# Two transformer layers with masked attention and a product-key expert feed-forward

A Trainium2 kernel in raw Bass, and a series of changes to it. Each change is traced through the code, then its result is given.

The kernel runs two layers over 256 tokens, each a normed attention block followed by a normed product-key feed-forward, with a separate instruction stream per engine. The sync engine loads weights through a ring of `R` = 4 slots, numbered in load order; ACT and DVE split each chunk into high and low parts, PE multiplies three partial products, and `used` counts the chunks that PE has finished. Attention handles 32 heads (16 heads by two query blocks) in a pipeline: PE scores, DVE adds the negated bias and finds the minimum, ACT exponentiates, DVE normalises, PE transposes, ACT copies to `pT`, PE multiplies by the values. Much of the working data lies in column ranges of one SBUF tensor, `big`, which later phases and the other layer reuse. Counting semaphores, many of them kept per layer in `S`, order the handovers.

## The inputs

The reference program's inputs, by name, type and shape:

~~~text
x: float32 [1, 256, 1024]
t5_bias: float32 [32, 8]
norm_mix: float32 [2, 1024]
norm_ffn: float32 [2, 1024]
ev_w_in: float32 [1, 1024, 1440]
ev_w_out: float32 [1, 1024, 1024]
mla_g_cq: float32 [1, 384]
mla_w_uq: float32 [1, 384, 8, 96]
mla_g_ckv: float32 [1, 256]
mla_w_ukv: float32 [1, 256, 8, 128]
mla_g_q: float32 [1, 96]
mla_g_k: float32 [1, 96]
swa_g_q: float32 [1, 64]
swa_g_k: float32 [1, 64]
swa_sinks: float32 [1, 8]
od_w_in: float32 [1, 1024, 3072]
od_w_out: float32 [1, 1024, 1024]
ca_g_q: float32 [1, 64]
ca_g_k: float32 [1, 64]
ca_rel_bias: float32 [1, 16, 320]
peer_w_query: float32 [2, 1024, 8, 2, 128]
peer_sub_keys: float32 [2, 8, 2, 128, 128]
peer_u: float32 [2, 16384, 1024]
peer_v: float32 [2, 16384, 1024]
~~~

## The kernel

This version passes the check below. Parts that the changes do not touch are left out, as marked.

~~~python
import concourse.bass as bass
import numpy as np
from concourse import mybir
from concourse.alu_op_type import AluOpType as ALU
from contextlib import ExitStack
F32 = mybir.dt.float32
F32R = mybir.dt.float32r
BF16 = mybir.dt.bfloat16
U32 = mybir.dt.uint32
ACT = mybir.ActivationFunctionType
AX = mybir.AxisListType
P = 128
D = 1024
T = 256
B = T // P
DC = D // P
DEPTH = 2
CHUNK = 64
EPS = 1e-6
BIG_NEG = -1e30
MLA_H, MLA_NOPE, MLA_ROPE, MLA_V = 8, 64, 32, 64
MLA_QK = MLA_NOPE + MLA_ROPE
QR, KVR = 384, 256
LAT = QR + KVR
SWA_H, SWA_KV, HD = 8, 2, 64
SWA_COL = LAT + MLA_ROPE
SWA_V_COL = SWA_COL + (SWA_H + SWA_KV) * HD
EVEN_IN = SWA_V_COL + SWA_KV * HD
T5_BUCKETS, T5_MAX = 32, 128
CA_H = 16
REL = 320
REL0 = 256
NK = 128
PH, TOPK = 8, 16
SLOTS = PH * TOPK
R = 4
SCRATCH_I2 = 88
GATE_GROUP = 24
TURN_GROUP = 28
WIN = {0: 12, 1: 24}
STREAM = {}
# ... lines 42 to 48 left out
C_COS, C_SIN, C_IOTA, C_IDENT, C_HALF, C_END = 0, 32, 64, 192, 320, 384
G_MIX, G_FFN, G_CQ, G_CKV, G_SQ, G_SK, G_CAQ, G_CAK, G_END = 0, 16, 32, 35, 37, 38, 39, 40, 41
# ... lines 51 to 69 left out
def trunk(nc, io, out, t5_scratch):
    ctx = ExitStack()
    with ctx:
        def sb(name, shape, dt=F32):
            return ctx.enter_context(nc.sbuf_tensor(name, shape, dt))
        def sb_shared(name, shape, twin, twin_shape, twin_dt):
            tensor = sb(name, shape, F32 if twin_dt is F32R else F32R)
            place = nc.sbuf_base - 4 * int(np.prod(shape[1:]))
            return tensor, nc.alloc_sbuf_tensor_at(twin, twin_shape, twin_dt, offset=place)
        def sem(name):
            return ctx.enter_context(nc.semaphore(name))
# ... lines 81 to 100 left out
        ps = ctx.enter_context(nc.psum_tensor("ps", [P, 8, 512], F32))
# ... lines 102 to 105 left out
        def view(at, size, parts=P):
            return big[0:parts, at:at + size]
# ... lines 108 to 122 left out
        S = {(la, n): sem(f"{n}_{la}") for la in range(DEPTH) for n in (
            "squares", "meansq", "invrms", "normed", "transposed", "gained", "split_hi", "split_lo",
            "bias_clear", "bias_in", "bias_neg", "proj_ready", "qk_turned", "qk_ready", "scores",
            "biased", "exped", "summed", "p_normed", "p_turned", "p_ready", "heads_done",
            "keys_in", "unit_out", "score_banks", "scores_kept", "search_done", "gate_exp",
            "gates_ready", "slots_turned", "slots_ready", "onehots", "l_ready", "r_ready", "g_ready",
# ... lines 129 to 135 left out
        def link(eng, s, ins):
            counts[s.name] = counts.get(s.name, 0) + 1
            ins.then_inc(s, 1)
            eng.wait_ge(s, counts[s.name])
        def source(layer, name, i):
            return io[f"{name}{layer}"][i]
        WIDTH = {(0, "in"): 960, (0, "uq"): 768}
        def width(layer, name):
            return WIDTH.get((layer, name), 1024)
        def lower_first(eng, *values):
            for v in values:
                eng.lower_val(v)
        def load(sp, layer, name, i):
            k = STREAM[layer, name] + i
            w = width(layer, name)
            if k >= R:
                sp.wait_ge(used, k - R + 1)
            sp.dma_start(ring[:, k % R, 0:w], source(layer, name, i)).then_inc(ring_full[k % R], 16)
        def load_loop(sp, layer, name):
            k0 = STREAM[layer, name]
            with sp.Fori(0, NK // R) as g:
                for j in range(R):
                    src = source(layer, name, g * R + j)
                    freed = g * R + (k0 + j - R + 1)
                    lower_first(sp, src.offset * 4, freed)
                    sp.wait_ge(used, freed)
                    sp.dma_start(ring[:, (k0 + j) % R, :], src).then_inc(ring_full[(k0 + j) % R], 16)
        def split_hi(act, k0, i, w=1024):
            g, j = i if isinstance(i, tuple) else (i // R, i % R)
            slot, turn = (k0 + j) % R, (k0 + j) // R
            act.wait_ge(ring_full[slot], (g + turn + 1) * 16)
            nc.scalar.activation(w_hi[:, slot, 0:w], ring[:, slot, 0:w], ACT.Copy).then_inc(hi_ready, 1)
        def split_lo(dve, k0, i, w=1024):
            g, j = i if isinstance(i, tuple) else (i // R, i % R)
            slot = (k0 + j) % R
            dve.wait_ge(hi_ready, g * R + (k0 + j + 1))
            nc.vector.tensor_tensor(w_lo[:, slot, 0:w], ring[:, slot, 0:w],
                                    w_hi[:, slot, 0:w].bitcast(F32), ALU.subtract).then_inc(lo_ready, 1)
        def product(acc, lhs, rhs, start, stop):
            nc.tensor.matmul(acc, lhs[0], rhs[0], start=start, stop=False)
            nc.tensor.matmul(acc, lhs[0], rhs[1], start=False, stop=False)
            return nc.tensor.matmul(acc, lhs[1], rhs[0], start=False, stop=stop)
        def acts(c, b):
            return h_hi[:, c, b * P:(b + 1) * P], h_lo[:, c, b * P:(b + 1) * P]
        def acts_wide(c):
            return h_hi[:, c, :], h_lo[:, c, :]
        def weights(k, a, n):
            return w_hi[:, k % R, a:a + n], w_lo[:, k % R, a:a + n]
        def acc_bank(b, n):
            return 4 + 2 * b + n
        def norm_base(which):
            return 2 if which else 0
        def ahead(la, which):
            name = "wq" if which else "in"
            return [(STREAM[la, name], i, width(la, name)) for i in range(R)]
        def norm_act(act, la, which):
# ... lines 192 to 204 left out
            for q in range(4):
                act.wait_ge(S[la, "gained"], 2 * n + q + 1)
                b, half = divmod(q, 2)
                src = view(4096 + q * 512, 512).rearrange("p (c t) -> p c t", c=4)
                nc.scalar.activation(h_hi[:, 4 * half:4 * half + 4, b * P:(b + 1) * P], src,
                                     ACT.Copy).then_inc(S[la, "split_hi"], 1)
        def norm_pool(pool, la, which):
            n = norm_base(which)
            pool.wait_ge(S[la, "meansq"], n // 2 + 1)
            nc.gpsimd.tensor_tensor(rstd[:, 0:B], stat[:, 0:B], const[:, C_HALF:C_HALF + B],
                                    ALU.pow).then_inc(S[la, "invrms"], 1)
        def norm_dve(dve, la, which):
# ... lines 217 to 221 left out
                split_lo(dve, *chunk)
            dve.wait_ge(S[la, "invrms"], n // 2 + 1)
            for b in range(B):
                nc.vector.tensor_scalar(view(2048 + b * D, D), x[:, b, :], rstd[:, b:b + 1], None,
                                        ALU.mult).then_inc(S[la, "normed"], 1)
            for chunk in ahead(la, which)[2:]:
                split_lo(dve, *chunk)
            g0 = (G_FFN if which else G_MIX) + DC * la
            for q in range(4):
                half = q % 2
                dve.wait_ge(S[la, "transposed"], 2 * n + q + 1)
                nc.vector.tensor_tensor(
                    view(4096 + q * 512, 512).rearrange("p (c t) -> p c t", c=4),
                    ps[:, q, :].rearrange("p (c t) -> p c t", c=4),
                    gain[:, g0 + 4 * half:g0 + 4 * half + 4].unsqueeze(2).to_broadcast([P, 4, P]),
                    ALU.mult).then_inc(S[la, "gained"], 1)
            for q in range(4):
                b, half = divmod(q, 2)
                dve.wait_ge(S[la, "split_hi"], 4 * n + q + 1)
                src = view(4096 + q * 512, 512).rearrange("p (c t) -> p c t", c=4)
                at = (slice(None), slice(4 * half, 4 * half + 4), slice(b * P, (b + 1) * P))
                nc.vector.tensor_tensor(h_lo[at], src, h_hi[at].bitcast(F32),
                                        ALU.subtract).then_inc(S[la, "split_lo"], 1)
        def norm_pe(pe, la, which):
            n = norm_base(which)
            for b in range(B):
                pe.wait_ge(S[la, "normed"], n + b + 1)
                for c in range(DC):
                    m = nc.tensor.transpose(ps[:, 2 * b + c // 4, (c % 4) * P:(c % 4 + 1) * P],
                                            view(2048 + b * D + c * P, P), ident)
                    if c % 4 == 3:
                        m.then_inc(S[la, "transposed"], 1)
            pe.wait_ge(S[la, "split_lo"], 4 * n + 4)
        PROJ = 0
        KV = PROJ + B * EVEN_IN
        QK = KV + B * 1024
        LATN = QK
        SWAN = QK + B * 16 * MLA_QK
        SWAD = SWAN + B * 10 * HD
        QKT = SWAD + B * 4 * HD
        SQT = QKT + 16 * T
        SKT = SQT + 4 * T
        MASK = SKT + 2 * T
        EBIAS = MASK + T
        EP = EBIAS + 8 * 3 * P
        ESQ = EP
        PCOLS = 2 * P + 1
        LATG = EP + 3200
        EPT = EP + 32 * PCOLS
        OQK = 0
        OV = OQK + B * 2048
        OQKT = OV + B * 1024
        OBIAS = OQKT + 16 * T
        OP = OBIAS + 16 * 3 * P
        OSQ = OP
        OPT = OP + 32 * PCOLS
        assert EPT + 4 * T <= NK * T and OPT + 4 * T <= NK * T
        proj = view(PROJ, B * EVEN_IN).rearrange("p (b n) -> p b n", b=B)
        kv = view(KV, B * 1024).rearrange("p (b n) -> p b n", b=B)
        qk = view(QK, B * 16 * MLA_QK).rearrange("p (r d) -> p r d", d=MLA_QK)
        swan = view(SWAN, B * 10 * HD).rearrange("p (b h d) -> p b h d", b=B, d=HD)
        swad = view(SWAD, B * 4 * HD).rearrange("p (b h d) -> p b h d", b=B, d=HD)
        latn = view(LATN, B * LAT).rearrange("p (b n) -> p b n", b=B)
        latg = view(LATG, 5 * T).rearrange("p (c t) -> p c t", c=5)
        qkT = view(QKT, 16 * T, MLA_QK).rearrange("p (r t) -> p r t", r=16)
        sqT = view(SQT, 4 * T).rearrange("p (r t) -> p r t", r=4)
        skT = view(SKT, 2 * T).rearrange("p (r t) -> p r t", r=2)
        oqk = view(OQK, B * 2048).rearrange("p (b n) -> p b n", b=B)
        ov = view(OV, B * 1024).rearrange("p (b n) -> p b n", b=B)
        oqkT = view(OQKT, 16 * T).rearrange("p (r t) -> p r t", r=16)
        T5_AT = EPT + 4 * T
        t5 = view(T5_AT, SWA_H, T5_BUCKETS)
        t5_hot = view(T5_AT + SWA_H, REL, T5_BUCKETS)
        t5_spread = view(T5_AT + SWA_H + REL, SWA_H * CHUNK, T5_BUCKETS).rearrange("p (h r) -> p h r", h=SWA_H)
        t5_rows = view(T5_AT + SWA_H + REL + SWA_H * CHUNK, SWA_H * REL, CHUNK).rearrange("p (h j) -> p h j", h=SWA_H)
        assert T5_AT + SWA_H + REL + SWA_H * CHUNK + SWA_H * REL <= NK * T
        def bias_tile(la, b, heads=None):
            h = SWA_H if la == 0 else CA_H
            at = (EBIAS if la == 0 else OBIAS) + b * h * P
            return view(at, h * (b + 1) * P).rearrange("p (h k) -> p h k", h=h)
        def bias_dmas(sp, la):
            h = SWA_H if la == 0 else CA_H
            table = t5_scratch if la == 0 else io["rel"]
            for c in range(T // CHUNK):
                first = max(0, c - 2) if la == 0 else 0
                keys = (c + 1 - first) * CHUNK
                q0 = (c % 2) * CHUNK
                src = bass.AP(tensor=table.tensor, offset=REL0 - (c - first) * CHUNK,
                              ap=[[h * REL - 1, CHUNK], [REL, h], [1, keys]])
                sp.dma_start(bias_tile(la, c // 2)[q0:q0 + CHUNK, :, first * CHUNK:(c + 1) * CHUNK],
                             src).then_inc(S[la, "bias_in"], 16)
        class Head:
            def __init__(self, la, i):
                self.b, self.keys = i % 2, (i % 2 + 1) * P
                self.h = h = i // 2
                b, nk = self.b, self.keys
                qs = slice(b * P, (b + 1) * P)
                self.sink = None
                if la == 1:
                    r = slice(64 * (h % 2), 64 * (h % 2) + 64)
                    self.q, self.k = oqkT[r, h // 2, qs], oqkT[r, 8 + h // 2, 0:nk]
                    self.bias = bias_tile(1, b)[:, h, :]
                    self.v = [ov[:, kb, h * HD:(h + 1) * HD] for kb in range(b + 1)]
                elif h < MLA_H:
                    self.q, self.k = qkT[:, h, qs], qkT[:, 8 + h, 0:nk]
                    self.bias = view(MASK + T - nk, nk)
                    self.v = [kv[:, kb, h * 128 + 64:h * 128 + 128] for kb in range(b + 1)]
                else:
                    s = h - MLA_H
                    r = slice(64 * (s % 2), 64 * (s % 2) + 64)
                    g = s // (SWA_H // SWA_KV)
                    self.q, self.k = sqT[r, s // 2, qs], skT[r, g, 0:nk]
                    self.bias = bias_tile(0, b)[:, s, :]
                    self.sink = nsink[:, s:s + 1]
                    c = SWA_V_COL + g * HD
                    self.v = [proj[:, kb, c:c + HD] for kb in range(b + 1)]
                self.p_at = (EP if la == 0 else OP) + i * PCOLS
                self.p = view(self.p_at, nk)
                self.p_sink = view(self.p_at, nk + (1 if self.sink is not None else 0))
                self.pT = view((EPT if la == 0 else OPT) + (i % 4) * T, nk)
                self.nmax = small[:, i:i + 1]
                self.sum = small[:, 64 + i:65 + i]
                self.inv = small[:, 128 + i:129 + i]
        NI = 2 * CA_H
        def heads_pe(pe, la):
            pe.wait_ge(S[la, "qk_ready"], 8)
            if la == 0:
                pe.wait_ge(S0["swa_ready"], 3)
            for i in range(NI + 3):
                if i < NI:
                    hd = Head(la, i)
                    if i >= 2:
                        pe.wait_ge(S[la, "biased"], i - 1)
                    nc.tensor.matmul(ps[:, i % 2, 0:hd.keys], hd.q, hd.k, start=True,
                                     stop=True).then_inc(S[la, "scores"], 1)
                if 2 <= i < NI + 2:
                    j = i - 2
                    hd = Head(la, j)
                    pe.wait_ge(S[la, "p_normed"], j + 1)
                    if j >= 2:
                        pe.wait_ge(S[la, "p_ready"], j - 1)
                    for kb in range(hd.b + 1):
                        m = nc.tensor.transpose(ps[:, 2 + j % 2, kb * P:(kb + 1) * P],
                                                hd.p[:, kb * P:(kb + 1) * P], ident)
                    m.then_inc(S[la, "p_turned"], 1)
                if i >= 3:
                    j = i - 3
                    hd = Head(la, j)
                    pe.wait_ge(S[la, "p_ready"], j + 1)
                    r = 64 * (hd.h % 2)
                    chunk = hd.h // 2
                    o = ps[r:r + 64, 4 + chunk // 2, (chunk % 2) * T + hd.b * P:(chunk % 2) * T + (hd.b + 1) * P]
                    for kb in range(hd.b + 1):
                        m = nc.tensor.matmul(o, hd.v[kb], hd.pT[:, kb * P:(kb + 1) * P],
                                             start=kb == 0, stop=kb == hd.b)
                    m.then_inc(S[la, "heads_done"], 1)
        def heads_dve(dve, la):
            dve.wait_ge(S[la, "bias_neg"], 1)
            for i in range(NI + 1):
                if i < NI:
                    hd = Head(la, i)
                    dve.wait_ge(S[la, "scores"], i + 1)
                    if hd.sink is not None:
                        nc.vector.tensor_copy(view(hd.p_at + hd.keys, 1), hd.sink)
                    nc.vector.tensor_tensor_reduce(
                        out=hd.p, in0=ps[:, i % 2, 0:hd.keys], in1=hd.bias, scale=1.0,
                        scalar=hd.sink if hd.sink is not None else 3e38, op0=ALU.add, op1=ALU.min,
                        accum_out=hd.nmax).then_inc(S[la, "biased"], 1)
                if i >= 1:
                    hd = Head(la, i - 1)
                    dve.wait_ge(S[la, "exped"], i)
                    nc.vector.reciprocal(hd.inv, hd.sum).then_inc(S[la, "summed"], 1)
                    dve.wait_ge(S[la, "summed"], i)
                    nc.vector.tensor_scalar(hd.p, hd.p, hd.inv, None,
                                            ALU.mult).then_inc(S[la, "p_normed"], 1)
            for q in range(4):
                dve.wait_ge(S[la, "split_hi"], 4 + q + 1)
                at = (slice(None), slice(2 * q, 2 * q + 2))
                nc.vector.tensor_tensor(h_lo[at], ps[:, 4 + q, :].rearrange("p (c t) -> p c t", c=2),
                                        h_hi[at].bitcast(F32), ALU.subtract).then_inc(S[la, "split_lo"], 1)
        def heads_act(act, la):
            for i in range(NI + 2):
                if i < NI:
                    hd = Head(la, i)
                    act.wait_ge(S[la, "biased"], i + 1)
                    nc.scalar.activation(hd.p_sink, hd.p_sink, ACT.Exp, bias=hd.nmax, scale=-1.0,
                                         accum_out=hd.sum).then_inc(S[la, "exped"], 1)
                if i >= 2:
                    j = i - 2
                    hd = Head(la, j)
                    act.wait_ge(S[la, "p_turned"], j + 1)
                    if j >= 4:
                        act.wait_ge(S[la, "heads_done"], j - 3)
                    nc.scalar.activation(hd.pT, ps[:, 2 + j % 2, 0:hd.keys],
                                         ACT.Copy).then_inc(S[la, "p_ready"], 1)
            for q in range(4):
                act.wait_ge(S[la, "heads_done"], 8 * (q + 1))
                nc.scalar.activation(h_hi[:, 2 * q:2 * q + 2, :],
                                     ps[:, 4 + q, :].rearrange("p (c t) -> p c t", c=2),
                                     ACT.Copy).then_inc(S[la, "split_hi"], 1)
        def in_pe(pe, la):
            k0 = STREAM[la, "in"]
            w = 480 if la == 0 else 512
            per = 4
            for i in range(WIN[la]):
                n, cc = divmod(i, per)
                pe.wait_ge(lo_ready, k0 + i + 1)
                if cc == 0 and n >= 2:
                    pe.wait_ge(S[la, "proj_ready"], 2 * (n - 1))
                for c2 in range(2):
                    for b in range(B):
                        m = product(ps[:, 4 + 2 * (n % 2) + b, 0:w], acts(2 * cc + c2, b),
                                    weights(k0 + i, c2 * w, w), start=cc == 0 and c2 == 0,
                                    stop=cc == per - 1 and c2 == 1)
                m.then_inc(used, 1)
        def wide_pe(pe, la, name, n_chunks, w, acts_at=0):
            k0 = STREAM[la, name]
            for c in range(n_chunks):
                pe.wait_ge(lo_ready, k0 + c + 1)
                for b in range(B):
                    for n in range(2):
                        m = product(ps[:, acc_bank(b, n), 0:w], acts(acts_at + c, b),
                                    weights(k0 + c, n * w, w), start=c == 0, stop=c == n_chunks - 1)
                m.then_inc(used, 1)
        def even_act(act):
            la = 0
            k0 = STREAM[0, "in"]
            for i in range(WIN[0] + 2):
                if R <= i < WIN[0]:
                    split_hi(act, k0, i, 960)
                if i >= 5 and i % 4 == 1:
                    n = i // 4 - 1
                    act.wait_ge(used, k0 + i - 1)
                    for b in range(B):
                        nc.scalar.activation(proj[:, b, n * 480:(n + 1) * 480],
                                             ps[:, 4 + 2 * (n % 2) + b, 0:480],
                                             ACT.Copy).then_inc(S[la, "proj_ready"], 1)
            act.wait_ge(S[la, "proj_ready"], 6)
            sq = view(ESQ, 2 * B * LAT).rearrange("p (s b n) -> p s b n", s=2, b=B)
            for s, c in enumerate((0, SWA_COL)):
                nc.scalar.activation(sq[:, s], proj[:, :, c:c + LAT], ACT.Square).then_inc(S0["lat_sq"], 1)
            for c in range(3):
                split_hi(act, STREAM[0, "uq"], c, 768)
            split_hi(act, STREAM[0, "ukv"], 0)
            act.wait_ge(S0["lat_gained"], 3)
            nc.scalar.activation(h_hi[:, 0:5, :], latg, ACT.Copy).then_inc(S0["lat_hi"], 1)
            for name, n_chunks, w, done in (("uq", 3, 384, "q_out"), ("ukv", 2, 512, "kv_out")):
                k0 = STREAM[0, name]
                if name == "ukv":
# ... lines 471 to 493 left out
        def even_pool(pool):
            pool.wait_ge(S0["lat_ms"], 1)
            nc.gpsimd.tensor_tensor(rstd[:, 0:24], stat[:, 0:24], const[:, C_HALF:C_HALF + 24],
                                    ALU.pow).then_inc(S0["lat_rstd"], 1)
            pool.wait_ge(S0["qk_ms"], 1)
            nc.gpsimd.tensor_tensor(rstd[:, 24:56], stat[:, 24:56], const[:, C_HALF:C_HALF + 32],
                                    ALU.pow).then_inc(S0["qk_rstd"], 1)
        def even_dve(dve):
# ... lines 502 to 576 left out
            link(dve, dve_link, last)
            half = MLA_ROPE // 2
            x1 = qk[:, :, MLA_NOPE:MLA_NOPE + half].rearrange("p (b r) f -> p b r f", b=B)
            x2 = qk[:, :, MLA_NOPE + half:].rearrange("p (b r) f -> p b r f", b=B)
            tmp = [view(ESQ + n * 512, 512).rearrange("p (b r f) -> p b r f", b=B, r=16) for n in range(4)]
            cs = [v.unsqueeze(2).to_broadcast([P, B, 16, half]) for v in (cos, sin)]
            nc.vector.tensor_tensor(tmp[0], x1, cs[0], ALU.mult)
            nc.vector.tensor_tensor(tmp[1], x2, cs[1], ALU.mult)
# ... lines 585 to 590 left out
        def even_pe(pe):
            in_pe(pe, 0)
            for b in range(B):
                pe.wait_ge(S0["lat_normed"], b + 1)
                for c in range(4):
                    m = nc.tensor.transpose(ps[:, b, c * P:(c + 1) * P], latn[:, b, c * P:(c + 1) * P], ident)
                m.then_inc(S0["lat_turned"], 1)
            for b in range(B):
                m = nc.tensor.transpose(ps[:, 2, b * P:(b + 1) * P], latn[:, b, 4 * P:5 * P], ident)
            m.then_inc(S0["lat_turned"], 1)
            pe.wait_ge(S0["lat_lo"], 1)
# ... lines 602 to 606 left out
            for b in range(B):
                for c in range(4):
                    m = nc.tensor.transpose(ps[:, 4 + b, c * P:(c + 1) * P],
                                            swan[:, b, 2 * c:2 * c + 2, :].rearrange("p h d -> p (h d)"), ident)
                m.then_inc(S0["swa_turned"], 1)
            for g in range(2):
                for b in range(B):
                    m = nc.tensor.transpose(ps[:, 6, g * T + b * P:g * T + (b + 1) * P],
                                            swad[:, b, 2 * g:2 * g + 2, :].rearrange("p h d -> p (h d)"), ident)
            m.then_inc(S0["swa_turned"], 1)
            pe.wait_ge(S0["qk_normed"], 3)
            for g in range(8):
# ... lines 619 to 621 left out
                for r in range(4):
                    m = nc.tensor.transpose(ps[0:MLA_QK, g, r * P:(r + 1) * P],
                                            qk[:, b * 16 + 4 * quad + r, :], ident)
                m.then_inc(S[0, "qk_turned"], 1)
# ... lines 626 to 639 left out
        def odd_pool(pool):
            pool.wait_ge(head_ms, 1)
            nc.gpsimd.tensor_tensor(rstd[:, 0:64], stat[:, 0:64], const[:, C_HALF:C_HALF + 64],
                                    ALU.pow).then_inc(head_rstd, 1)
# ... lines 644 to 667 left out
        def copy_odd(eng, where, g):
            b, quad = divmod(g, 4)
            eng.wait_ge(S[1, "qk_turned"], g + 1)
            dst = oqkT[:, 4 * quad:4 * quad + 4, b * P:(b + 1) * P]
            src = ps[:, g, :].rearrange("p (r t) -> p r t", r=4)
            gcol = gain[:, G_CAQ + quad // 2:G_CAQ + quad // 2 + 1]
            if where is nc.scalar:
                nc.scalar.activation(dst, src, ACT.Copy, scale=gcol).then_inc(S[1, "qk_ready"], 1)
            else:
                nc.vector.tensor_scalar(dst, src, gcol, None, ALU.mult).then_inc(S[1, "qk_ready"], 1)
        def odd_pe(pe):
            in_pe(pe, 1)
            for g in range(8):
# ... lines 681 to 684 left out
                for r in range(4):
                    c = 4 * quad + r
                    m = nc.tensor.transpose(ps[:, g, r * P:(r + 1) * P], oqk[:, b, c * P:(c + 1) * P], ident)
                m.then_inc(S[1, "qk_turned"], 1)
        def out_act(act, la):
            for c in range(R, 8):
                split_hi(act, STREAM[la, "out"], c)
        def out_pe(pe, la):
            pe.wait_ge(S[la, "split_lo"], 8)
            wide_pe(pe, la, "out", 8, 512)
        def out_dve(dve, la):
            for c in range(R, 8):
                split_lo(dve, STREAM[la, "out"], c)
            add_acc(dve, la, STREAM[la, "out"] + 8)
        def add_acc(dve, la, done):
            dve.wait_ge(used, done)
            for b in range(B):
                for n in range(2):
                    v = x[:, b, n * 512:(n + 1) * 512]
                    m = nc.vector.tensor_tensor(v, v, ps[:, acc_bank(b, n), :], ALU.add)
            m.then_inc(S[la, "x_done"], 1)
        QTP = 8192
        KEYS = QTP + 16 * T
        TAIL = SCRATCH_I2 * T
        SC = TAIL
        CAND = SC + B * 2048
        EQ = CAND + 2048
        TV = EQ + 2048
        TI = TV + 256
        TF = TI + 256
        GV = TF + 256
        GI = GV + B * SLOTS
        GA = GI + SLOTS
        GB = GA + SLOTS
        GT = GB + SLOTS
# ... lines 720 to 722 left out
        def unit_bank(m):
            return ps[:, m % 2, 0:T]
# ... lines 725 to 733 left out
        def score_bank(hp, b):
            return 2 + 2 * ((hp // 4) % 2) + b
        def scores_pe(pe, la, hp):
# ... lines 737 to 741 left out
            for b in range(B):
                m = nc.tensor.matmul(ps[:, score_bank(hp, b), (hp % 4) * P:(hp % 4 + 1) * P],
                                     qTp[:, hp, b * P:(b + 1) * P], keysT[:, hp, :], start=True, stop=True)
            if hp % 4 == 3:
                m.then_inc(S[la, "score_banks"], 1)
        def peer_pe(pe, la):
# ... lines 748 to 757 left out
            for w in range(3):
                for b in range(B):
                    m = nc.tensor.transpose(ps[:, 2 + w // 2, (w % 2) * T + b * P:(w % 2) * T + (b + 1) * P],
                                            sel[:, w, b, :], ident)
            m.then_inc(S[la, "slots_turned"], 1)
# ... lines 763 to 766 left out
            def gate_matrices(g):
                for s in range(2):
# ... lines 769 to 772 left out
                    for t in range(8):
                        m = nc.tensor.matmul(ps[:, 2 * s + t // 4, (t % 4) * P:(t % 4 + 1) * P],
                                             factor_l[:, s, t, :], factor_r[:, s, t, :],
                                             start=True, stop=True)
                    m.then_inc(S[la, "g_ready"], 1)
            gate_matrices(0)
# ... lines 779 to 781 left out
            def v_group(g, start=False, stop=False):
                for j in range(R):
# ... lines 784 to 792 left out
                    m.then_inc(used, 1)
            v_group(0, start=True)
            with pe.Fori(1, NK // R - 1) as g:
                v_group(g)
            v_group(NK // R - 1, stop=True)
        def peer_act(act, la):
            norm_act(act, la, 1)
# ... lines 800 to 808 left out
            def gelu(g, j):
                act.wait_ge(used, g * R + (ku + j + 1))
                nc.scalar.activation(big[:, bass.ds((g * R + j) * T, T)], unit_bank(j),
                                     ACT.Gelu_apprx_tanh).then_inc(S[la, "unit_out"], 1)
            def u_group(g):
                for j in range(R):
                    split_hi(act, ku, (g, j))
                    if j >= 2:
                        gelu(g, j - 2)
                    else:
                        gelu(g - 1, R - 2 + j)
# ... lines 820 to 831 left out
            def factors(g, s):
                act.wait_ge(S[la, "onehots"], 2 * g + s + 1)
                if not (isinstance(g, int) and g == 0):
                    act.wait_ge(S[la, "g_ready"], 2 * g + s - 1)
                nc.scalar.activation(factor_r[:, s], onehot[:, s, 1].rearrange("p i t -> p t i"),
                                     ACT.Copy).then_inc(S[la, "r_ready"], 1)
# ... lines 838 to 846 left out
            def v_group(g):
                for j in range(R):
                    if not (isinstance(g, int) and g == 0):
                        split_hi(act, kv_, (g, j))
                    if not (isinstance(g, int) and g * R + j < 2):
                        act.wait_ge(used, g * R + (kv_ + j - 1))
                    nc.scalar.activation(g_hi[:, j % 2, :], big[:, bass.ds((g * R + j) * T, T)],
                                         ACT.Copy).then_inc(S[la, "gated_hi"], 1)
# ... lines 855 to 878 left out
        def peer_dve(dve, la):
# ... lines 880 to 886 left out
            def next_split():
                split_lo(dve, ku, done[0])
                done[0] += 1
# ... lines 890 to 893 left out
            def every(cost):
                def between():
                    spent[0] += cost
                    if spent[0] >= 12 and done[0] < SCRATCH_I2 - R:
                        spent[0] = 0
                        next_split()
                return between
# ... lines 901 to 910 left out
            for b in range(B):
# ... lines 912 to 927 left out
                for s in range(2):
                    keys = tf.rearrange("p (h s) k -> p h s k", s=2)[:, :, s, :]
                    link(dve, dve_link, nc.vector.tensor_tensor(
                        eq, pick[s].unsqueeze(2).to_broadcast([P, SLOTS, TOPK]), iota16, ALU.is_equal))
                    next_split()
                    link(dve, dve_link, nc.vector.tensor_tensor(
                        eq4, eq4, keys.unsqueeze(2).to_broadcast([P, PH, TOPK, TOPK]), ALU.mult))
                    next_split()
                    link(dve, dve_link, nc.vector.tensor_reduce(sel[:, s, b, :], eq, AX.X, ALU.add))
# ... lines 937 to 945 left out
            def split_groups(first, last):
                with dve.Fori(first, last) as g:
                    for j in range(R):
                        split_lo(dve, ku, (g, j))
# ... lines 950 to 974 left out
            def gate(g, s):
                dve.wait_ge(S[la, "g_ready"], 2 * g + s + 1)
                v = acts_big[:, :, bass.ds(g * 16 + 8 * s, 8)]
                nc.vector.tensor_tensor(
                    v, v, ps[:, 2 * s:2 * s + 2, :].rearrange("p b (t i) -> p i (b t)", t=4),
                    ALU.mult).then_inc(S[la, "g_used"], 1)
# ... lines 981 to 990 left out
            def v_group(g):
                for j in range(R):
                    if not (isinstance(g, int) and g == 0 and j < 2):
                        split_lo(dve, kv_, (g, j))
                    dve.wait_ge(S[la, "gated_hi"], g * R + j + 1)
                    nc.vector.tensor_tensor(g_lo[:, j % 2, :], big[:, bass.ds((g * R + j) * T, T)],
                                            g_hi[:, j % 2, :].bitcast(F32),
                                            ALU.subtract).then_inc(S[la, "gated_lo"], 1)
# ... lines 999 to 1002 left out
        def keep_scores(dve, la, q):
            dve.wait_ge(S[la, "score_banks"], q + 1)
            for b in range(B):
                nc.vector.tensor_copy(view(SC + b * 2048 + q * 512, 512),
                                      ps[:, score_bank(4 * q, b), :]).then_inc(S[la, "scores_kept"], 1)
        def clear_masked(pool, la):
            for b in range(B):
                t = bias_tile(la, b)
                nc.gpsimd.memset(t[0:CHUNK, :, (2 * b + 1) * CHUNK:], BIG_NEG).then_inc(S[la, "bias_clear"], 1)
                pool.wait_ge(S[la, "bias_clear"], b + 1)
            if la == 0:
                nc.gpsimd.memset(bias_tile(0, 1)[CHUNK:P, :, 0:CHUNK], BIG_NEG).then_inc(S[la, "bias_clear"], 1)
                pool.wait_ge(S[0, "bias_clear"], 3)
        def negate_bias(pool, la):
            pool.wait_ge(S[la, "bias_in"], 16 * (T // CHUNK))
            n = (SWA_H if la == 0 else CA_H) * 3 * P
            at = view(EBIAS if la == 0 else OBIAS, n)
            nc.gpsimd.tensor_scalar(at, at, -1.0, 0.0, ALU.mult, ALU.add).then_inc(S[la, "bias_neg"], 1)
        def factors_pool(pool, la):
            def factors(g, s):
                pool.wait_ge(S[la, "onehots"], 2 * g + s + 1)
                if not (isinstance(g, int) and g == 0):
                    pool.wait_ge(S[la, "g_ready"], 2 * g + s - 1)
                nc.gpsimd.tensor_tensor(
                    factor_l[:, s], onehot[:, s, 0].rearrange("p i t -> p t i"),
                    gateT[:, bass.ds(g * 16 + 8 * s, 8)].unsqueeze(2).to_broadcast([P, 8, P]),
                    ALU.mult).then_inc(S[la, "l_ready"], 1)
            pool.wait_ge(used, STREAM[la, "v"])
            factors(0, 0)
            factors(0, 1)
            with pool.Fori(1, T // 16) as g:
                factors(g, 0)
                factors(g, 1)
        block = ctx.enter_context(nc.Block())
        @block.sync
        def _(sp):
            for c, (dst, src) in enumerate(((const, io["const"]), (gain, io["gain"]), (grow, io["grow"]),
                                            (nsink, io["sink"]))):
                sp.dma_start(dst[:, :], src).then_inc(consts_in, 16)
            for b in range(B):
                sp.dma_start(x[:, b, :], io["x"][b]).then_inc(consts_in, 16)
            for i in range(R):
                load(sp, 0, "in", i)
            sp.dma_start(t5, io["t5"]).then_inc(table_in, 16)
            sp.dma_start(t5_hot, io["t5_onehot"]).then_inc(table_in, 16)
            sp.wait_ge(table_copied, SWA_H)
            sp.dma_start(t5_scratch, t5_rows).then_inc(table_stored, 16)
            sp.wait_ge(table_stored, 16)
            sp.wait_ge(S[0, "bias_clear"], 3)
            bias_dmas(sp, 0)
            for la in range(DEPTH):
                for i in range(R if la == 0 else 0, WIN[la]):
                    load(sp, la, "in", i)
                if la == 1:
                    sp.wait_ge(S[1, "bias_clear"], 2)
                    bias_dmas(sp, 1)
                else:
                    for name, n in (("uq", 3), ("ukv", 2)):
                        for i in range(n):
                            load(sp, 0, name, i)
                for i in range(8):
                    load(sp, la, "out", i)
                for i in range(2 * PH):
                    if i == 4:
                        sp.wait_ge(S[la, "heads_done"], NI)
                        sp.dma_start(view(KEYS, 16 * P), io[f"keys{la}"]).then_inc(S[la, "keys_in"], 16)
                    load(sp, la, "wq", i)
                load_loop(sp, la, "u")
                load_loop(sp, la, "v")
            sp.wait_ge(S[1, "x_done"], 2)
            for b in range(B):
                sp.dma_start(out[b], x[:, b, :]).then_inc(out_stored, 16)
            sp.wait_ge(out_stored, 16 * B)
        @block.gpsimd
        def _(pool):
            clear_masked(pool, 0)
            nc.gpsimd.memset(view(MASK, T), 0.0).then_inc(pool_link, 1)
            pool.wait_ge(pool_link, 1)
            nc.gpsimd.memset(view(MASK + T - CHUNK, CHUNK, CHUNK), -BIG_NEG).then_inc(pool_link, 1)
            pool.wait_ge(pool_link, 2)
            norm_pool(pool, 0, 0)
            negate_bias(pool, 0)
            even_pool(pool)
            norm_pool(pool, 0, 1)
            factors_pool(pool, 0)
            norm_pool(pool, 1, 0)
            clear_masked(pool, 1)
            odd_pool(pool)
            negate_bias(pool, 1)
            norm_pool(pool, 1, 1)
            factors_pool(pool, 1)
        @block.tensor
        def _(pe):
            norm_pe(pe, 0, 0)
            pe.wait_ge(table_in, 32)
            pe.wait_ge(table_spread, 1)
            for h in range(SWA_H):
                if h >= 4:
                    pe.wait_ge(table_copied, h - 3)
                nc.tensor.matmul(ps[0:CHUNK, 4 + h % 4, 0:REL], t5_spread[:, h, :], t5_hot,
                                 start=True, stop=True).then_inc(table_made, 1)
            pe.wait_ge(table_copied, SWA_H)
            even_pe(pe)
            heads_pe(pe, 0)
            out_pe(pe, 0)
            peer_pe(pe, 0)
            norm_pe(pe, 1, 0)
            odd_pe(pe)
            heads_pe(pe, 1)
            out_pe(pe, 1)
            peer_pe(pe, 1)
        @block.scalar
        def _(act):
            norm_act(act, 0, 0)
            even_act(act)
            heads_act(act, 0)
            out_act(act, 0)
            peer_act(act, 0)
            norm_act(act, 1, 0)
            odd_act(act)
# ... lines 1123 to 1153 left out
def kernel(x, t5_bias, norm_mix, norm_ffn, ev_w_in, ev_w_out, mla_g_cq, mla_w_uq, mla_g_ckv, mla_w_ukv,
# ... lines 1155 to 1158 left out
    def cc(a):
        return np.ascontiguousarray(a)
    def rows(a, n):
        return np.broadcast_to(np.asarray(a).reshape(1, n), (P, n))
    def cols(a):
        return np.asarray(a).reshape(-1, P).T
    def doubled(a):
        return np.concatenate([np.asarray(a).reshape(-1)] * 2).reshape(P, 1)
    def column_groups(w, n):
        w = np.asarray(w).reshape(DC // 2, 2, P, -1, n)
        return cc(w.transpose(3, 0, 2, 1, 4).reshape(-1, P, 2 * n))
    arrays = {
# ... lines 1171 to 1177 left out
        "t5_onehot": t5_onehot(),
        "rel": cc(np.broadcast_to(np.asarray(ca_rel_bias).reshape(1, CA_H, REL), (CHUNK, CA_H, REL))),
        "in0": column_groups(ev_w_in, 480),
        "in1": column_groups(od_w_in, 512),
# ... lines 1182 to 1186 left out
    for la in range(DEPTH):
        w = np.asarray(peer_w_query[la]).reshape(DC, P, 2 * PH, P)
        arrays[f"wq{la}"] = cc(w.transpose(2, 1, 0, 3).reshape(2 * PH, P, D))
        keys = np.asarray(peer_sub_keys[la]).reshape(2 * PH, NK, P)
        arrays[f"keys{la}"] = cc(keys.transpose(2, 0, 1).reshape(P, 2 * PH * NK))
        u = np.asarray(peer_u[la]).reshape(NK, NK, DC, P)
        arrays[f"u{la}"] = cc(u.transpose(1, 3, 2, 0).reshape(NK, P, D))
        arrays[f"v{la}"] = cc(np.asarray(peer_v[la]).reshape(NK, NK, D).transpose(1, 0, 2))
    nc = bacc.Bacc("TRN2", target_bir_lowering=False, num_devices=1)
    io = {n: nc.dram_tensor(f"{n}_dram", a.shape, F32, kind="ExternalInput").ap() for n, a in arrays.items()}
    out = nc.dram_tensor("out", (B, P, D), F32, kind="ExternalOutput").ap()
    t5_scratch = nc.dram_tensor("t5_distances", (CHUNK, SWA_H, REL), F32, kind="Internal").ap()
# ... lines 1199 to 1202 left out
~~~

## The check

Each version is built for the chip and then run in the instruction-level simulator with its race detector on. The run must end, and the outputs must be finite and agree with the reference within bounds. A version can fail by a data race (a PSUM bank conflict among them), a semaphore race, a deadlock, NaN or inf, wrong values, a read of memory that it has not written, or a refusal by the build. The simulator fills memory that was never written with NaN and refuses most reads of bytes that still belong to an earlier tile.

## Change 1, to the kernel above

~~~diff
--- before.py
+++ after.py
@@ -1064,7 +1064,7 @@
                     load(sp, la, "out", i)
                 for i in range(2 * PH):
                     if i == 4:
-                        sp.wait_ge(S[la, "heads_done"], NI)
+                        sp.wait_ge(S[la, "heads_done"], CA_H)
                         sp.dma_start(view(KEYS, 16 * P), io[f"keys{la}"]).then_inc(S[la, "keys_in"], 16)
                     load(sp, la, "wq", i)
                 load_loop(sp, la, "u")
~~~

The change lowers the `heads_done` count that the sync engine awaits before the keys DMA into `view(KEYS, 16 * P)` from `NI` to `CA_H`. Two things are to be checked: whether every layer 0 read of the `qkT`, `sqT` and `skT` bytes under `KEYS` is ordered before that DMA, and whether every layer 1 read of the `bias_tile` bytes there is ordered before it too.

`KEYS` is 12288 and the DMA writes 2048 columns, 12288 to 14335. In layer 0 `qkT` spans 9792 to 13887 and `sqT` 13888 to 14911; `skT` starts at 14912, outside. The last reader there is the score product of index 23 (`sqT` row 1), which PE issues five iterations after the one that raises `heads_done` to 16. Yet `sp` has by then passed `load(sp, la, "wq", i)` for `i` = 3, whose `sp.wait_ge(used, k - R + 1)` asks for 12 + 3 + 2 + 8 = 25 chunks. The 25th is the eighth `out` chunk. `out_pe` first waits for `split_lo` 8, which needs `split_hi` 8, which `heads_act` raises after `heads_done` 32. All 32 heads precede the DMA.

In layer 1 `bias_tile(1, 1)` starts at 12288 with 256 columns a head, so the DMA covers heads 0 to 7, read by DVE at the odd indices 1 to 15. `heads_done` 16 follows `p_ready` 16, `p_turned` 16, `p_normed` 16, `exped` 16 and `biased` 16, so index 15 has been read. The `used` wait before layer 1's DMA covers those reads as well.

Verdict: it passes the check.

Result: the version passed the check.

## Change 2, to the kernel above

~~~diff
--- before.py
+++ after.py
@@ -339,33 +339,37 @@
                 self.p = view(self.p_at, nk)
                 self.p_sink = view(self.p_at, nk + (1 if self.sink is not None else 0))
                 self.pT = view((EPT if la == 0 else OPT) + (i % 4) * T, nk)
+                half = (i // 2) % 2 * T
+                self.scores = ps[:, i % 2, half:half + nk]
+                self.turned = ps[:, 2 + i % 2, half:half + nk]
                 self.nmax = small[:, i:i + 1]
                 self.sum = small[:, 64 + i:65 + i]
                 self.inv = small[:, 128 + i:129 + i]
         NI = 2 * CA_H
+        NORM_LAG, TURN_LAG, VALUE_LAG = 2, 3, 4
         def heads_pe(pe, la):
             pe.wait_ge(S[la, "qk_ready"], 8)
             if la == 0:
                 pe.wait_ge(S0["swa_ready"], 3)
-            for i in range(NI + 3):
+            for i in range(NI + VALUE_LAG):
                 if i < NI:
                     hd = Head(la, i)
-                    if i >= 2:
-                        pe.wait_ge(S[la, "biased"], i - 1)
-                    nc.tensor.matmul(ps[:, i % 2, 0:hd.keys], hd.q, hd.k, start=True,
+                    if i >= 4:
+                        pe.wait_ge(S[la, "biased"], i - 3)
+                    nc.tensor.matmul(hd.scores, hd.q, hd.k, start=True,
                                      stop=True).then_inc(S[la, "scores"], 1)
-                if 2 <= i < NI + 2:
-                    j = i - 2
+                if TURN_LAG <= i < NI + TURN_LAG:
+                    j = i - TURN_LAG
                     hd = Head(la, j)
                     pe.wait_ge(S[la, "p_normed"], j + 1)
-                    if j >= 2:
-                        pe.wait_ge(S[la, "p_ready"], j - 1)
+                    if j >= 4:
+                        pe.wait_ge(S[la, "p_ready"], j - 3)
                     for kb in range(hd.b + 1):
-                        m = nc.tensor.transpose(ps[:, 2 + j % 2, kb * P:(kb + 1) * P],
+                        m = nc.tensor.transpose(hd.turned[:, kb * P:(kb + 1) * P],
                                                 hd.p[:, kb * P:(kb + 1) * P], ident)
                     m.then_inc(S[la, "p_turned"], 1)
-                if i >= 3:
-                    j = i - 3
+                if i >= VALUE_LAG:
+                    j = i - VALUE_LAG
                     hd = Head(la, j)
                     pe.wait_ge(S[la, "p_ready"], j + 1)
                     r = 64 * (hd.h % 2)
@@ -377,21 +381,22 @@
                     m.then_inc(S[la, "heads_done"], 1)
         def heads_dve(dve, la):
             dve.wait_ge(S[la, "bias_neg"], 1)
-            for i in range(NI + 1):
+            for i in range(NI + NORM_LAG):
                 if i < NI:
                     hd = Head(la, i)
                     dve.wait_ge(S[la, "scores"], i + 1)
                     if hd.sink is not None:
                         nc.vector.tensor_copy(view(hd.p_at + hd.keys, 1), hd.sink)
                     nc.vector.tensor_tensor_reduce(
-                        out=hd.p, in0=ps[:, i % 2, 0:hd.keys], in1=hd.bias, scale=1.0,
+                        out=hd.p, in0=hd.scores, in1=hd.bias, scale=1.0,
                         scalar=hd.sink if hd.sink is not None else 3e38, op0=ALU.add, op1=ALU.min,
                         accum_out=hd.nmax).then_inc(S[la, "biased"], 1)
-                if i >= 1:
-                    hd = Head(la, i - 1)
-                    dve.wait_ge(S[la, "exped"], i)
+                if i >= NORM_LAG:
+                    j = i - NORM_LAG
+                    hd = Head(la, j)
+                    dve.wait_ge(S[la, "exped"], j + 1)
                     nc.vector.reciprocal(hd.inv, hd.sum).then_inc(S[la, "summed"], 1)
-                    dve.wait_ge(S[la, "summed"], i)
+                    dve.wait_ge(S[la, "summed"], j + 1)
                     nc.vector.tensor_scalar(hd.p, hd.p, hd.inv, None,
                                             ALU.mult).then_inc(S[la, "p_normed"], 1)
             for q in range(4):
@@ -400,19 +405,19 @@
                 nc.vector.tensor_tensor(h_lo[at], ps[:, 4 + q, :].rearrange("p (c t) -> p c t", c=2),
                                         h_hi[at].bitcast(F32), ALU.subtract).then_inc(S[la, "split_lo"], 1)
         def heads_act(act, la):
-            for i in range(NI + 2):
+            for i in range(NI + TURN_LAG):
                 if i < NI:
                     hd = Head(la, i)
                     act.wait_ge(S[la, "biased"], i + 1)
                     nc.scalar.activation(hd.p_sink, hd.p_sink, ACT.Exp, bias=hd.nmax, scale=-1.0,
                                          accum_out=hd.sum).then_inc(S[la, "exped"], 1)
-                if i >= 2:
-                    j = i - 2
+                if i >= TURN_LAG:
+                    j = i - TURN_LAG
                     hd = Head(la, j)
                     act.wait_ge(S[la, "p_turned"], j + 1)
                     if j >= 4:
                         act.wait_ge(S[la, "heads_done"], j - 3)
-                    nc.scalar.activation(hd.pT, ps[:, 2 + j % 2, 0:hd.keys],
+                    nc.scalar.activation(hd.pT, hd.turned,
                                          ACT.Copy).then_inc(S[la, "p_ready"], 1)
             for q in range(4):
                 act.wait_ge(S[la, "heads_done"], 8 * (q + 1))
~~~

The change gives scores and transposed probabilities four half-bank places each in `ps`, relaxes the reuse waits, and runs normalising, turning and value products one head later. Two things are to be checked: whether each `ps` half is rewritten only after its last read and bank sharing stays safe, and whether the shifted waits of `heads_pe`, `heads_dve` and `heads_act` can all be met.

Head `i` takes bank `i % 2` and half `(i // 2) % 2 * T`, so a place recurs every four heads. Its next writer, `i + 4`, waits for `biased` at `i + 1`, which follows DVE's read, and the next writer of a turned place waits for `p_ready` at `i + 1`: the bytes are safe. Heads 0 and 2, however, share bank 0. PE's product for head 0 fills columns 0 to 127 and raises `scores` to 1, which releases DVE's read. PE goes on to head 1 in bank 1, then to head 2 in columns 256 to 383 of bank 0. There `if i >= 4:` skips the wait, and no turn or value product has yet waited in its place. PE can write bank 0 on all 128 partitions while DVE reads it. The Trainium skill's PSUM page states that two engines in one bank and quadrant collide even at disjoint columns, and that the read returns wrong data.

The shifted waits can be met. PE issues score `i` before turning head `i - 3`, DVE normalises that head needing no later score, ACT copies it in iteration `i`, and PE uses the copy in iteration `i + 1`. No circle forms; the bank collision decides.

Verdict: it fails with a data race.

Result: the version failed with a data race.

~~~text
PsumBankConflict: PSUM bank conflict (core 0): DVE READ(ps) and the earlier PE WRITE(ps) both use PSUM bank 0, partitions 0-31, and nothing orders them: the earlier instruction is PE instruction #285 and engine DVE is only synchronized with PE instructions through #283. Two engines may not access one 2048-byte PSUM bank within the same 32-partition quadrant at the same time, reads included and whether or not their bytes overlap (here partitions 0-127 on PE and 0-127 on DVE): the bank is one single-ported RAM per partition and the hardware does not arbitrate. On trn2 the NEFF runs to completion and NRT reports TRAINIUM_NC_ERROR_TYPE_PSUM_COLLISION (NRT_EXEC_COMPLETED_WITH_ERR, code 1004), a colliding read can return corrupted data and a colliding Activation or DVE write is mostly dropped; measured for every pairing of a PE write, an Activation read or write and a DVE read or write in one block, clean across quadrants and across banks. Order the two with a semaphore wait, or put them on different banks. (neuron-cc's scheduler fences such pairs, in a pass concourse does not run; Tile serializes the accesses to each PSUM bank.)
[cut]
~~~

## Change 3, to the kernel above

~~~diff
--- before.py
+++ after.py
@@ -274,7 +274,7 @@
         OBIAS = OQKT + 16 * T
         OP = OBIAS + 16 * 3 * P
         OSQ = OP
-        OPT = OP + 32 * PCOLS
+        OPT = OP + CA_H * PCOLS
         assert EPT + 4 * T <= NK * T and OPT + 4 * T <= NK * T
         proj = view(PROJ, B * EVEN_IN).rearrange("p (b n) -> p b n", b=B)
         kv = view(KV, B * 1024).rearrange("p (b n) -> p b n", b=B)
~~~

The change moves `OPT`, the base of layer 1's four `pT` slots, from 32 to `CA_H` strides of `PCOLS` past `OP`. Two things are to be checked: whether `heads_dve` writes each `hd.p` only after earlier heads' `pT` in the same columns has been written and read, and whether `heads_act` writes each `pT` only after any `hd.p` there has been transposed.

`OPT` becomes 16384 + 16 * 257 = 20496, so `pT` slot 2 starts at 20496 + 512 = 21008. Head 17's `hd.p` starts at 16384 + 17 * 257 = 20753 and takes 256 columns, through 21008: its last column is the first of slot 2, where head 14's `pT` lies. In `heads_pe`, iteration 17 issues head 17's score product, then turns head 15, then multiplies head 14's values by `hd.pT`. `heads_dve` writes head 17's `hd.p` after `dve.wait_ge(S[la, "scores"], i + 1)`, a count of 18 raised by the first of those three. Its latest `exped` wait, 16, says nothing of the third. DVE can therefore write column 21008 before or while PE reads it for head 14.

`heads_act` fills slot 2 for head 14 after `p_turned` 15 and `heads_done` 11, whereas head 17 counts as turned only at `p_turned` 18, and DVE's waits, `scores` 18 and `exped` 16, do not cover this copy, which ACT issues after `exped` 17; so this write is unordered with DVE's at the same column. The copies for heads 16 to 19 do wait for their own `p_turned`, which covers the `hd.p` beneath them. Column 21008 is a data race on `big`.

Verdict: it fails with a data race.

Result: the version failed with a data race.

~~~text
RaceCondition: Single-core race (core 0)
WRITE(big) without proper synchronization with prior op READ(big) which is PE instruction #6208, but this WRITE is only synchronized with PE instructions through #6205.
Prior Instruction I-2738 :  PE Matmult wait:S[p_ready_1]>=15 out=[dt.float32@ps_set+264960:[[4096, 64], [1, 128]]] in=[dt.float32@big_set+21008:[[32768, 128], [1, 128]], dt.float32@big_set+4544:[[32768, 128], [1, 64]]] start_tensor_calc=True stop_tensor_calc=True tile_size=(128, 64) tile_position=(0, 64)  update:S[heads_done_1]++1
[cut]
~~~
